# One transformer layer with compressed and causal attention, convolution and MLP

A Trainium2 kernel in Tile, and a series of changes to it. Each change is traced through the code, then its result is given.

The kernel runs one layer for 512 tokens: normalisation, query, key and value products, three gated attention branches, a gated convolution, an output projection and an MLP. `Weights` streams chunks of `flat` through three raw buffers and splits each into a high part `w_hi` and a low part `w_lo`, four slots per tag, so that `mm3` forms a product from three matmuls. `tile_t` and `kv_gemm` walk the chunks by the running index `ci`, and each of their steps calls `slot`, which first issues the entries of `due` that have come due and then at most the head of `items`. In this way the attention work is interleaved with the long weight products. The framework tracks reads and writes of each tile in the order in which the code issues them and places the waits between engines.

## The inputs

The reference program's inputs, by name, type and shape:

~~~text
x: float32 [1, 512, 1024]
norm1_g: float32 [1, 1024]
w_in: float32 [1, 1024, 6424]
q_norm_g: float32 [1, 64]
k_norm_g: float32 [1, 3, 64]
cmp_pos_k: float32 [1, 32, 64]
cmp_pos_v: float32 [1, 32, 64]
w_cmp_k: float32 [1, 2048, 64]
w_cmp_v: float32 [1, 2048, 64]
conv_w: float32 [1, 3, 1024]
w_branch_a: float32 [1, 512, 1024]
w_branch_b: float32 [1, 1024, 1024]
w_out: float32 [1, 1024, 1024]
norm2_g: float32 [1, 1024]
w_up: float32 [1, 1024, 4096]
w_down: float32 [1, 4096, 1024]
~~~

## The kernel

This version passes the check below.

~~~python
from contextlib import ExitStack
import concourse.bass as bass
import concourse.tile as tile
from concourse import mybir
F32 = mybir.dt.float32
F32R = mybir.dt.float32r
AF = mybir.ActivationFunctionType
ALU = mybir.AluOpType
AX = mybir.AxisListType
PSUM = bass.MemoryType.PSUM
P = 128
S = 512
DM = 1024
NH = 8
HD = 64
NT = S // P
NKO = DM // P
NFF = 4 * DM // P
EPS = 1e-6
NEG = -1.0e30
WMAX = 1024
Q0, KC0, VC0, KS0, VS0, KW0, VW0, G0 = 0, 512, 640, 768, 896, 1024, 1152, 1280
CB0, CC0, CX0, GA0, GB0 = 1304, 2328, 3352, 4376, 5400
C_POSK, C_POSV, C_GQ, C_GK, C_CW = 0, 16, 32, 33, 36
C_QS, C_SL, C_ID, C_DD, C_DC, C_MK = 60, 68, 76, 204, 716, 844
C_ALL = 972
class Weights:
    def __init__(self, nc, raw, hl, flat, sizes):
        self.nc, self.raw, self.hl, self.flat = nc, raw, hl, flat
        self.sizes = sizes
        self.offs = [0]
        for n in sizes:
            self.offs.append(self.offs[-1] + P * n)
        self.loaded = {}
        self.parts = {}
        self.nl = 0
        self.step = 0
        self.ns = 0
    def load_to(self, i):
        while self.nl <= min(i, len(self.sizes) - 1):
            k, n = self.nl, self.sizes[self.nl]
            t = self.raw.tile([P, WMAX], F32, name="w_raw", tag="w_raw")
            src = self.flat[self.offs[k] : self.offs[k] + P * n].rearrange("(p n) -> p n", p=P)
            self.nc.sync.dma_start(t[:, :n], src)
            self.loaded[k] = t
            self.nl += 1
    def split_step(self):
        nc, k = self.nc, self.ns
        if k >= len(self.sizes):
            return
        n = self.sizes[k]
        if self.step == 0:
            self.load_to(k)
            hi = self.hl.tile([P, WMAX], F32R, name="w_hi", tag="w_hi")
            lo = self.hl.tile([P, WMAX], F32R, name="w_lo", tag="w_lo")
            self.parts[k] = (hi, lo)
        hi, lo = self.parts[k]
        t = self.loaded[k]
        v = slice(0, n // 2) if self.step < 2 else slice(n // 2, n)
        if self.step % 2 == 0:
            nc.scalar.activation(hi[:, v], t[:, v], AF.Copy)
        else:
            nc.vector.tensor_tensor(lo[:, v], t[:, v], hi[:, v].bitcast(F32), ALU.subtract)
        self.step = (self.step + 1) % 4
        if self.step == 0:
            self.loaded.pop(k)
            self.ns += 1
            self.load_to(self.ns + 2)
    def split_to(self, i):
        while self.ns <= min(i, len(self.sizes) - 1):
            self.split_step()
    def get(self, i):
        self.split_to(i)
        return self.parts[i]
def layer(tc, flat, sizes, x, cst, wck, wcv, g1, g2, out):
    nc = tc.nc
    top = ExitStack()
    def pool(name, bufs=1, psum=False, side=None):
        kw = dict(name=name, bufs=bufs, reuse_waits="tile")
        if psum:
            kw["space"] = PSUM
        if side:
            kw["side"] = side
        es = ExitStack()
        p = es.enter_context(tc.tile_pool(**kw))
        return p, es.close
    top.enter_context(tc.manual_schedule())
    cp, close_cp = pool("cp")
    wraw, close_wraw = pool("wraw", 3)
    whl, close_whl = pool("whl", 4)
    xtp, close_xtp = pool("xtp")
    qkv, close_qkv = pool("qkv")
    sp, close_sp = pool("sp", side="right")
    pre, close_pre = pool("pre")
    ps_t, close_ps_t = pool("ps_t", 2, psum=True, side="left")
    ps_tr, close_ps_tr = pool("ps_tr", 2, psum=True, side="left")
    ps_acc, close_ps_acc = pool("ps_acc0", 4, psum=True, side="left")
    W = Weights(nc, wraw, whl, flat, sizes)
    xs = [sp.tile([P, DM], F32, name=f"x{c}") for c in range(NT)]
    g1b = sp.tile([P, DM], F32, name="g1b")
    cs = cp.tile([P, C_ALL], F32, name="cs")
    warm = cp.tile([P, 1], F32, name="warm")
    nc.vector.memset(warm, 1.0)
    nc.scalar.activation(warm, warm, AF.Sqrt)
    def load_x(c):
        nc.sync.dma_start(xs[c], x[c * P : (c + 1) * P, :])
    for b in range(2):
        nc.sync.dma_start(xs[0][:, b * 512 : b * 512 + 512], x[0:P, b * 512 : b * 512 + 512])
    nc.sync.dma_start(g1b, g1.partition_broadcast(P))
    nc.scalar.dma_start(cs[:, C_ID : C_ID + P], cst[:, C_ID : C_ID + P])
    W.load_to(1)
    load_x(1)
    W.load_to(2)
    wck_t = pre.tile([P, 16, HD], F32, name="wck_t")
    wcv_t = pre.tile([P, 16, HD], F32, name="wcv_t")
    ident = cs[:, C_ID : C_ID + P]
    junk = sp.tile([P, DM], F32, name="junk")
    st1 = cp.tile([P, NT], F32, name="st1")
    xh = xtp.tile([P, NKO, S], F32R, name="xh")
    xl = xtp.tile([P, NKO, S], F32R, name="xl")
    def rms_scale(dst, ss, n):
        nc.vector.tensor_scalar(dst, ss, 1.0 / n, EPS, op0=ALU.mult, op1=ALU.add)
        nc.scalar.activation(dst, dst, AF.Sqrt)
        nc.vector.reciprocal(dst, dst)
    def norm_chunk(c):
        ss = st1[:, c : c + 1]
        if c == 0:
            nc.scalar.activation(junk[:, :512], xs[c][:, :512], AF.Square, accum_out=ss)
            nc.vector.tensor_tensor_reduce(
                junk[:, 512:], xs[c][:, 512:], xs[c][:, 512:], 1.0, 0.0,
                op0=ALU.mult, op1=ALU.add, accum_out=warm,
            )
            nc.vector.tensor_tensor(ss, ss, warm, ALU.add)
        else:
            nc.scalar.activation(junk, xs[c], AF.Square, accum_out=ss)
        rms_scale(ss, ss, DM)
        for b in range(2):
            v = slice(b * 512, b * 512 + 512)
            nc.vector.scalar_tensor_tensor(
                xs[c][:, v], xs[c][:, v], ss, g1b[:, v], op0=ALU.mult, op1=ALU.mult
            )
    def transpose_chunk(psp, src, hi, lo, c):
        for kk in range(2):
            pt = psp.tile([P, 4, P], F32, name="ptr", tag="tr")
            for k in range(4):
                ko = 4 * kk + k
                nc.tensor.transpose(pt[:, k, :], src[:, ko * P : (ko + 1) * P], ident)
            h = hi[:, 4 * kk : 4 * kk + 4, c * P : (c + 1) * P]
            nc.scalar.activation(h, pt, AF.Copy)
            nc.vector.tensor_tensor(
                lo[:, 4 * kk : 4 * kk + 4, c * P : (c + 1) * P], pt, h.bitcast(F32), ALU.subtract
            )
    def mm3(ps, a, b, start, stop):
        nc.tensor.matmul(ps, a[0], b[0], start=start, stop=False)
        nc.tensor.matmul(ps, a[0], b[1], start=False, stop=False)
        nc.tensor.matmul(ps, a[1], b[0], start=False, stop=stop)
    q_sb = pre.tile([P, NT, 512], F32, name="q_sb")
    q_ss = cp.tile([P, NT, NH], F32, name="q_ss")
    sq = pre.tile([P, 512], F32, name="sq")
    norm_chunk(0)
    W.split_to(0)
    transpose_chunk(ps_tr, xs[0], xh, xl, 0)
    load_x(2)
    load_x(3)
    nc.sync.dma_start(cs[:, :C_ID], cst[:, :C_ID])
    nc.sync.dma_start(cs[:, C_ID + P :], cst[:, C_ID + P :])
    nc.sync.dma_start(wck_t, wck.rearrange("p (l e) -> p l e", e=HD))
    nc.sync.dma_start(wcv_t, wcv.rearrange("p (l e) -> p l e", e=HD))
    W.split_to(1)
    norm_chunk(1)
    W.split_to(3)
    def xpart(ko, c):
        t = slice(c * P, (c + 1) * P)
        return xh[:, ko, t], xl[:, ko, t]
    for c in range(NT):
        ps = ps_acc.tile([P, 512], F32, name="acc", tag="acc")
        for kp in range(4):
            hi, lo = W.get(kp)
            for k in range(2):
                ko = 2 * kp + k
                w = slice(k * 512, (k + 1) * 512)
                mm3(ps, xpart(ko, c), (hi[:, w], lo[:, w]), ko == 0, ko == NKO - 1)
            if kp == 1 and c + 1 < NT:
                transpose_chunk(ps_tr, xs[c + 1], xh, xl, c + 1)
                if c + 2 < NT:
                    norm_chunk(c + 2)
            if c == NT - 1 and kp < 3:
                W.split_to(4 + kp)
        nc.scalar.activation(q_sb[:, c, :], ps, AF.Copy)
        nc.scalar.activation(sq, ps, AF.Square)
        nc.vector.tensor_reduce(
            q_ss[:, c, :], sq.rearrange("p (h d) -> p h d", d=HD), AX.X, ALU.add
        )
    rms_scale(q_ss, q_ss, HD)
    for c in range(NT):
        v = q_sb[:, c, :].rearrange("p (h d) -> p h d", d=HD)
        (nc.gpsimd if c % 2 else nc.vector).tensor_tensor(
            v, v, q_ss[:, c, :].unsqueeze(2).to_broadcast([P, NH, HD]), ALU.mult
        )
    close_sp()
    zp, close_zp = pool("zp", side="right")
    cvp, close_cvp = pool("cvp", 2, side="right")
    items = []
    pos = [0]
    due = []
    def later(k, fn):
        due.append((pos[0] + k, fn))
    def slot():
        pos[0] += 1
        for d in [d for d in due if d[0] <= pos[0]]:
            due.remove(d)
            d[1]()
        if items and items[0][0] <= pos[0]:
            items.pop(0)[1]()
    def drain():
        while items or due:
            slot()
    def tile_t(ci, rhs, nko, psp, tag="acc"):
        ps = psp.tile([P, S], F32, name="acc", tag=tag)
        tile_t_into(ps, ci, rhs, nko)
        return ps
    def tile_t_into(ps, ci, rhs, nko, n0=0, n1=S, ahead=2):
        hi, lo = W.get(ci)
        for ko in range(nko):
            w = slice(ko * P, (ko + 1) * P)
            mm3(
                ps[:, n0:n1],
                (hi[:, w], lo[:, w]),
                (rhs[0][:, ko, n0:n1], rhs[1][:, ko, n0:n1]),
                ko == 0,
                ko == nko - 1,
            )
            if W.ns <= ci + ahead and ko % 2 == 0:
                W.split_step()
            slot()
        W.split_to(ci + ahead)
    KAB = {}
    for nm in ("ka", "kb", "va", "vb"):
        KAB[nm] = pre.tile([P, 8, 2, 32], F32, name=nm)
        if nm[1] == "b":
            nc.gpsimd.memset(KAB[nm][:, :, :, 31:32], 0.0)
    def cmp_rows(ps, nm, cpos):
        k = 0
        for half, ab in enumerate("ab"):
            dst = KAB[nm + ab]
            n = 32 - half
            for g in range(2):
                for par in range(2):
                    o = slice(par * HD, (par + 1) * HD)
                    src = ps[g * HD : (g + 1) * HD, :].rearrange(
                        "d (c l two) -> d two l c", two=2, l=8
                    )[:, par, :, half:]
                    pp = cs[o, cpos + 8 * half : cpos + 8 * half + 8]
                    k += 1
                    later(k // 2, lambda d=dst[o, :, g, 0:n], src=src, pp=pp, n=n: nc.vector.tensor_tensor(
                        d, src, pp.unsqueeze(2).to_broadcast([HD, 8, n]), ALU.add
                    ))
    ci = 4
    ps = tile_t(ci, (xh, xl), NKO, ps_t)
    ci += 1
    cmp_rows(ps, "k", C_POSK)
    kn = pre.tile([P, NT, 4, 2, HD], F32, name="kn")
    k_ss = cp.tile([P, NT, 4], F32, name="k_ss")
    gates = cp.tile([P, NT, 24], F32, name="gates")
    V = qkv.tile([P, NT, 4, 2, HD], F32R, name="V")
    KS1 = [qkv.tile([P, S], F32R, name=f"KS1_{i}") for i in range(4)]
    KS2 = [qkv.tile([P, S], F32R, name=f"KS2_{i}") for i in range(4)]
    QS = [qkv.tile([P, S], F32R, name=f"QS_{h}") for h in range(NH)]
    gq8 = cp.tile([P, NH], F32, name="gq8")
    nc.vector.tensor_scalar(
        gq8, cs[:, C_QS : C_QS + NH], cs[:, C_GQ : C_GQ + 1], None, op0=ALU.mult
    )
    def q_item(hp):
        pt = ps_tr.tile([P, 4, P], F32, name="ptr", tag="tr")
        for c in range(NT):
            nc.tensor.transpose(pt[:, c, :], q_sb[:, c, hp * P : (hp + 1) * P], ident)
        flat_pt = pt.rearrange("p c t -> p (c t)")
        for e in range(2):
            h = 2 * hp + e
            a, b = slice(e * HD, (e + 1) * HD), slice((1 - e) * HD, (2 - e) * HD)
            sc = gq8[a, h : h + 1]
            nc.scalar.activation(QS[h][a, :], flat_pt[a, :], AF.Copy, scale=sc)
            nc.vector.scalar_tensor_tensor(
                QS[h][b, :], flat_pt[a, :], sc, QS[h][a, :].bitcast(F32),
                op0=ALU.mult, op1=ALU.subtract,
            )
    def k_item(i):
        pt = ps_tr.tile([P, 4, P], F32, name="ptr", tag="tr")
        for c in range(NT):
            nc.tensor.transpose(
                pt[:, c, :], kn[:, c, i, :, :].rearrange("p a d -> p (a d)"), ident
            )
        flat_pt = pt.rearrange("p c t -> p (c t)")
        sc = cs[:, C_GK + 1 + i // 2 : C_GK + 2 + i // 2]
        nc.scalar.activation(KS1[i], flat_pt, AF.Copy, scale=sc)
        nc.vector.scalar_tensor_tensor(
            KS2[i], flat_pt, sc, KS1[i].bitcast(F32), op0=ALU.mult, op1=ALU.subtract
        )
    kcn = cp.tile([64, 2, HD], F32, name="kcn")
    vcn = cp.tile([64, 2, HD], F32R, name="vcn")
    kc_ss = cp.tile([64, 1], F32, name="kc_ss")
    KC = qkv.tile([P, 2, 2, 32], F32R, name="KC")
    VC = qkv.tile([P, 2, 2, HD], F32R, name="VC")
    def compress(ps, nm, w):
        for l in range(16):
            src = KAB[nm + "ab"[l // 8]][:, l % 8, :, :].rearrange("p g c -> p (g c)")
            nc.tensor.matmul(ps, src, w[:, l, :], start=(l == 0), stop=(l == 15))
    def cmp_k():
        ps = ps_tr.tile([P, S], F32, name="ptr", tag="tr")
        compress(ps[:64, :HD], "k", wck_t)
        nc.scalar.activation(kcn[:, 0, :], ps[:64, :HD], AF.Square, accum_out=kc_ss)
        rms_scale(kc_ss, kc_ss, HD)
        for a in range(2):
            nc.vector.tensor_scalar(kcn[:, a, :], ps[:64, :HD], kc_ss, None, op0=ALU.mult)
    def cmp_v():
        ps = ps_tr.tile([P, S], F32, name="ptr", tag="tr")
        compress(ps[:64, :HD], "v", wcv_t)
        nc.scalar.activation(vcn[:, 0, :], ps[:64, :HD], AF.Copy)
        nc.vector.tensor_tensor(
            vcn[:, 1, :], ps[:64, :HD], vcn[:, 0, :].bitcast(F32), ALU.subtract
        )
        for g in range(2):
            for r in range(4):
                dst = VC[32 * r : 32 * r + 32, g, :, :]
                src = vcn[32 * g : 32 * g + 32, :, :].bitcast(F32)
                if r % 2:
                    nc.vector.tensor_copy(dst, src)
                else:
                    nc.scalar.activation(dst, src, AF.Copy)
    def cmp_kt():
        pt = ps_tr.tile([P, 4, P], F32, name="ptr", tag="tr")
        nc.tensor.transpose(pt[:, 0, :64], kcn.rearrange("p a d -> p (a d)"), ident[:64, :64])
        sc = cs[:, C_GK : C_GK + 1]
        src = pt[:, 0, :64].rearrange("p (g c) -> p g c", g=2)
        nc.scalar.activation(KC[:, :, 0, :], src, AF.Copy, scale=sc)
        nc.vector.scalar_tensor_tensor(
            KC[:, :, 1, :], src, sc, KC[:, :, 0, :].bitcast(F32), op0=ALU.mult, op1=ALU.subtract
        )
    def kv_gemm(ci):
        acc = [ps_acc.tile([P, 512], F32, name="acc", tag="acc") for _ in range(NT)]
        for kp in range(4):
            hi, lo = W.get(ci + kp)
            W.split_to(ci + kp + 2)
            for k in range(2):
                ko = 2 * kp + k
                w = slice(k * 268, (k + 1) * 268)
                for c in range(NT):
                    mm3(acc[c][:, :268], xpart(ko, c), (hi[:, w], lo[:, w]), ko == 0, ko == NKO - 1)
                slot()
        return acc
    p0 = pos[0]
    for hp in range(4):
        items.append((p0 + 1 + 2 * hp, lambda hp=hp: q_item(hp)))
    items.append((p0 + 11, cmp_k))
    items.append((p0 + 23, cmp_kt))
    acc = kv_gemm(ci)
    ci += 4
    for c in range(NT):
        kraw = acc[c][:, :256].rearrange("p (b d) -> p b d", d=HD)
        nc.scalar.activation(sq[:, :256], acc[c][:, :256], AF.Square)
        nc.scalar.activation(kn[:, c, :, 0, :], kraw, AF.Copy)
        nc.scalar.activation(gates[:, c, 0:12], acc[c][:, 256:268], AF.Copy)
        nc.vector.tensor_reduce(
            k_ss[:, c, :], sq[:, :256].rearrange("p (b d) -> p b d", d=HD), AX.X, ALU.add
        )
    rms_scale(k_ss, k_ss, HD)
    for c in range(NT):
        r = k_ss[:, c, :].unsqueeze(2).to_broadcast([P, 4, HD])
        nc.vector.tensor_tensor(kn[:, c, :, 1, :], kn[:, c, :, 0, :], r, ALU.mult)
        nc.gpsimd.tensor_tensor(kn[:, c, :, 0, :], kn[:, c, :, 0, :], r, ALU.mult)
    ps = tile_t(ci, (xh, xl), NKO, ps_t)
    ci += 1
    cmp_rows(ps, "v", C_POSV)
    kt = items.pop()
    for i in range(4):
        items.append((p0 + 16 + 2 * i, lambda i=i: k_item(i)))
    items.append(kt)
    items.append((p0 + 24, cmp_v))
    acc = kv_gemm(ci)
    ci += 4
    for c in range(NT):
        vraw = acc[c][:, :256].rearrange("p (b d) -> p b d", d=HD)
        nc.scalar.activation(gates[:, c, 12:24], acc[c][:, 256:268], AF.Copy)
        nc.scalar.activation(V[:, c, :, 0, :], vraw, AF.Copy)
        nc.vector.tensor_tensor(
            V[:, c, :, 1, :], vraw, V[:, c, :, 0, :].bitcast(F32), ALU.subtract
        )
    drain()
    close_ps_acc()
    close_pre()
    ps_sc, close_ps_sc = pool("ps_sc", 3, psum=True, side="left")
    ps_pv, close_ps_pv = pool("ps_pv", 1, psum=True, side="left")
    ap, close_ap = pool("att")
    pcs = [ap.tile([P, NH, 32], F32, name=f"pc{c}") for c in range(NT)]
    pct = [[ap.tile([P, S], F32R, name=f"pct{g}{i}") for i in range(2)] for g in range(2)]
    pbuf = [
        [ap.tile([P, P * (c + 1)], F32, name=f"p{b}_{c}") for c in range(NT)] for b in range(2)
    ]
    ptb = [[ap.tile([P, 1408], F32R, name=f"pt{b}{i}") for i in range(2)] for b in range(2)]
    for t in ptb[0] + ptb[1]:
        nc.gpsimd.memset(t[:, 0:P].bitcast(F32), 0.0)
    nc.scalar.activation(gates, gates, AF.Exp, scale=-1.0)
    nc.vector.tensor_scalar(gates, gates, 1.0, None, op0=ALU.add)
    nc.vector.reciprocal(gates, gates)
    cst_s = cp.tile([P, NT, NH], F32, name="cst_s")
    def cmp_scores(c):
        t = slice(c * P, (c + 1) * P)
        ps = ps_sc.tile([P, NH, 2, 32], F32, name="scc", tag="sc")
        for h in range(NH):
            g = h // 4
            nc.tensor.matmul(
                ps[:, h, :, :], QS[h][:, t], KC[:, g, :, :].rearrange("p a c -> p (a c)"),
                start=True, stop=True,
            )
        pc = pcs[c]
        s = cst_s[:, c, :]
        dc = cs[:, C_DC + 32 * c : C_DC + 32 * c + 32].unsqueeze(1).to_broadcast([P, NH, 32])
        mk = cs[:, C_MK + 32 * c : C_MK + 32 * c + 32].unsqueeze(1).to_broadcast([P, NH, 32])
        sl = cs[:, C_SL : C_SL + NH].unsqueeze(2).to_broadcast([P, NH, 32])
        sb = s.unsqueeze(2).to_broadcast([P, NH, 32])
        nc.vector.tensor_tensor(pc, ps[:, :, 0, :], dc, ALU.add)
        nc.vector.tensor_tensor(pc, ps[:, :, 1, :], pc, ALU.add)
        nc.vector.tensor_reduce(s, pc, AX.X, ALU.max)
        nc.gpsimd.tensor_tensor(pc, pc, sb, ALU.subtract)
        nc.gpsimd.tensor_tensor(pc, pc, sl, ALU.mult)
        def second():
            nc.scalar.activation(pc, pc, AF.Exp)
            nc.gpsimd.tensor_tensor(pc, pc, mk, ALU.mult)
        def third():
            nc.vector.tensor_reduce(s, pc, AX.X, ALU.add)
            nc.vector.tensor_scalar(s, s, 1.0e-30, None, op0=ALU.max)
            nc.vector.reciprocal(s, s)
            nc.vector.tensor_tensor(s, s, gates[:, c, 0:NH], ALU.mult)
            nc.gpsimd.tensor_tensor(pc, pc, sb, ALU.mult)
        later(3, second)
        later(6, third)
    def cmp_pt(g):
        pt = ps_tr.tile([P, 4, P], F32, name="ptr", tag="tr")
        for c in range(NT):
            nc.tensor.transpose(
                pt[:, c, :], pcs[c][:, 4 * g : 4 * g + 4, :].rearrange("p r c -> p (r c)"), ident
            )
        flat_pt = pt.rearrange("p c t -> p (c t)")
        hi, lo = pct[g]
        nc.scalar.activation(hi, flat_pt, AF.Copy)
        nc.vector.tensor_tensor(lo, flat_pt, hi.bitcast(F32), ALU.subtract)
    units = [(h, br) for h in range(NH) for br in range(2)]
    nst = cp.tile([P, 2, 2, NT], F32, name="nst")
    oT = zp.tile([P, 4, S], F32, name="oT")
    pv_now = [None]
    def u_scores(u, c):
        h, br = units[u]
        i = br * 2 + h // 4
        p = pbuf[u % 2]
        mn, sm = nst[:, u % 2, 0, :], nst[:, u % 2, 1, :]
        n = P * (c + 1)
        nn = max(n, 256)
        t = slice(c * P, (c + 1) * P)
        ps = ps_sc.tile([P, S], F32, name="sc", tag="sc")
        nc.tensor.matmul(ps[:, :nn], QS[h][:, t], KS1[i][:, :nn], start=True, stop=False)
        nc.tensor.matmul(ps[:, :nn], QS[h][:, t], KS2[i][:, :nn], start=False, stop=True)
        dd = cs[:, C_DD + S - n : C_DD + S]
        nc.vector.tensor_tensor_reduce(
            p[c], ps[:, :n], dd, -(2.0 ** -(h + 1)), 3.0e38,
            op0=ALU.add, op1=ALU.min, accum_out=mn[:, c : c + 1],
        )
        def expo():
            nc.scalar.activation(
                p[c], p[c], AF.Exp, scale=-1.0, bias=mn[:, c : c + 1], accum_out=sm[:, c : c + 1]
            )
        def norm():
            r = sm[:, c : c + 2]
            nc.vector.tensor_scalar(r, r, 1.0e-30, None, op0=ALU.max)
            nc.vector.reciprocal(r, r)
            nc.vector.tensor_tensor(r, r, gates[:, c : c + 2, (br + 1) * NH + h], ALU.mult)
            for k in (c + 1, c):
                nc.gpsimd.tensor_scalar(
                    p[k], p[k], sm[:, k : k + 1], 1.0, op0=ALU.mult, op1=ALU.mult
                )
        later(1, expo)
        if c % 2 == 0:
            later(3, norm)
    PT_AT = {3: 128, 2: 256, 1: 512, 0: 896}
    def u_trans(u, grp):
        p = pbuf[u % 2]
        pth, ptl = ptb[u % 2]
        pt = ps_tr.tile([P, S], F32, name="ptu", tag="tr")
        n = 0
        for j in grp:
            for c in range(j, NT):
                nc.tensor.transpose(pt[:, n : n + P], p[c][:, j * P : (j + 1) * P], ident)
                n += P
        at = slice(PT_AT[grp[0]], PT_AT[grp[0]] + n)
        nc.scalar.activation(pth[:, at], pt[:, :n], AF.Copy)
        later(1, lambda: nc.vector.tensor_tensor(
            ptl[:, at], pt[:, :n], pth[:, at].bitcast(F32), ALU.subtract
        ))
    def u_pv(u, js):
        h, br = units[u]
        g = h // 4
        pth, ptl = ptb[u % 2]
        if br == 0 and js[0] == 0:
            pv_now[0] = ps_pv.tile([P, S], F32, name="pv", tag="pv")
        pv = pv_now[0]
        for j in js:
            at, q0 = (0, 256) if j == 3 else (PT_AT[j], j * P)
            w = S - q0
            v = V[:, j, br * 2 + g, :, :].rearrange("p a d -> p (a d)")
            nc.tensor.matmul(
                pv[:, q0:], v, pth[:, at : at + w], start=(br == 0 and j == 0), stop=False
            )
            nc.tensor.matmul(
                pv[:HD, q0:], v[:, :HD], ptl[:, at : at + w], start=False, stop=False
            )
    def u_fin(u):
        h = units[u][0]
        g, r = h // 4, h % 4
        pv = pv_now[0]
        rr = slice(32 * r, 32 * r + 32)
        v = VC[rr, g, :, :].rearrange("p a d -> p (a d)")
        chi, clo = pct[g]
        nc.tensor.matmul(pv[:HD, :], v[:, :HD], clo[rr, :], start=False, stop=False)
        nc.tensor.matmul(pv, v, chi[rr, :], start=False, stop=True)
        up = cvp.tile([HD, S], F32, name="pv_up", tag="pv_up", bufs=1)
        nc.scalar.activation(up, pv[HD:, :], AF.Copy)
        nc.vector.tensor_tensor(
            oT[(h % 2) * HD : (h % 2 + 1) * HD, h // 2, :], pv[:HD, :], up, ALU.add
        )
    nu = len(units)
    seq = []
    for u in range(nu + 2):
        s = [lambda c=c, u=u: u_scores(u, c) for c in (3, 2, 1, 0)] if u < nu else []
        t, f = [], []
        if 1 <= u <= nu:
            t = [lambda g=g, v=u - 1: u_trans(v, g) for g in ((3, 2), (1,), (0,))]
        if u >= 2:
            f = [lambda j=j, v=u - 2: u_pv(v, j) for j in ((0, 1), (2, 3))]
            if units[u - 2][1]:
                f.append(lambda v=u - 2: u_fin(v))
        for k in range(4):
            seq += s[k : k + 1]
            if k:
                seq += t[k - 1 : k]
            if u < 2 and k % 2:
                seq.append(lambda c=2 * u + k // 2: cmp_scores(c))
        seq += f[:2]
        if u == 3:
            seq += [lambda g=g: cmp_pt(g) for g in range(2)]
        seq += f[2:]
    step = (3 * NKO * NKO - 14) / len(seq)
    items.extend((pos[0] + 5 + int(i * step), x) for i, x in enumerate(seq))
    z = zp.tile([P, NKO, S], F32, name="z")
    us = [cvp.tile([P, S + 2], F32, name=f"u{b}", bufs=1) for b in range(2)]
    for u in us:
        nc.gpsimd.memset(u[:, 0:2], 0.0)
    for j in range(NKO):
        u = us[j % 2]
        cw = [cs[:, C_CW + 3 * j + k : C_CW + 3 * j + k + 1] for k in range(3)]
        c_sb = cvp.tile([P, S], F32, name="c_sb", tag="c_sb", bufs=1)
        y = cvp.tile([P, S], F32, name="y", tag="y", bufs=1)
        ps_c = tile_t(ci, (xh, xl), NKO, ps_t)
        later(1, lambda c_sb=c_sb, ps=ps_c: nc.scalar.activation(c_sb, ps, AF.Copy))
        ps_x = tile_t(ci + 1, (xh, xl), NKO, ps_t)
        def conv_u(u=u, y=y, c_sb=c_sb, ps=ps_x, cw=cw):
            nc.vector.tensor_tensor(u[:, 2:], ps, c_sb, ALU.mult)
            nc.gpsimd.tensor_scalar(y, u[:, 2:], cw[2], 1.0, op0=ALU.mult, op1=ALU.mult)
        def conv_y(k, u=u, y=y, cw=cw):
            nc.vector.scalar_tensor_tensor(
                y, u[:, k : k + S], cw[k], y, op0=ALU.mult, op1=ALU.add
            )
        later(1, conv_u)
        later(4, lambda f=conv_y: f(1))
        later(6, lambda f=conv_y: f(0))
        ps_b = tile_t(ci + 2, (xh, xl), NKO, ps_t)
        later(1, lambda j=j, y=y, ps=ps_b: nc.vector.tensor_tensor(z[:, j, :], ps, y, ALU.mult))
        ci += 3
    drain()
    for f in (close_ps_pv, close_ps_sc, close_ap, close_cvp, close_qkv):
        f()
    bp, close_bp = pool("bp")
    zh = bp.tile([P, NKO, S], F32R, name="zh")
    zl = bp.tile([P, NKO, S], F32R, name="zl")
    oh = bp.tile([P, 4, S], F32R, name="oh")
    ol = bp.tile([P, 4, S], F32R, name="ol")
    mp, close_mp = pool("mp", side="right")
    mh = mp.tile([P, NKO, S], F32R, name="mh")
    ml = mp.tile([P, NKO, S], F32R, name="ml")
    gp, close_gp = pool("gp", 2)
    def split(hi, lo, src):
        nc.scalar.activation(hi, src, AF.Copy)
        nc.vector.tensor_tensor(lo, src, hi.bitcast(F32), ALU.subtract)
    for n in range(NKO):
        sg = []
        for i in range(2):
            ps = tile_t(ci, (xh, xl), NKO, ps_t)
            s = gp.tile([P, S], F32, name=f"sg{i}", tag=f"sg{i}")
            nc.scalar.activation(s, ps, AF.Sigmoid)
            sg.append(s)
            ci += 1
            if n == 0 and i == 0:
                for k in range(4):
                    split(oh[:, k, :], ol[:, k, :], oT[:, k, :])
            if n == 0 and i == 1:
                for k in range(NKO):
                    split(zh[:, k, :], zl[:, k, :], z[:, k, :])
        ps = tile_t(ci, (oh, ol), 4, ps_t)
        nc.vector.tensor_tensor(sg[0], ps, sg[0], ALU.mult)
        ps = tile_t(ci + 1, (zh, zl), NKO, ps_t)
        nc.vector.tensor_tensor(sg[1], ps, sg[1], ALU.mult)
        nc.vector.tensor_tensor(sg[0], sg[0], sg[1], ALU.add)
        split(mh[:, n, :], ml[:, n, :], sg[0])
        ci += 2
    for f in (close_gp, close_bp, close_xtp):
        f()
    hp_, close_hp = pool("hp")
    hh = hp_.tile([P, NKO, S], F32R, name="hh")
    hl = hp_.tile([P, NKO, S], F32R, name="hl")
    x1 = [hp_.tile([P, DM], F32, name=f"x1_{c}") for c in range(NT)]
    np_, close_np = pool("np")
    g2b = np_.tile([P, DM], F32, name="g2b")
    junk2 = np_.tile([P, 512], F32, name="junk2")
    hn = [np_.tile([P, DM], F32, name=f"hn{b}") for b in range(2)]
    st2 = cp.tile([P, NT, 2], F32, name="st2")
    for c in range(NT):
        nc.scalar.dma_start(x1[c], x[c * P : (c + 1) * P, :])
    nc.scalar.dma_start(g2b, g2.partition_broadcast(P))
    ps_acc, close_ps_acc = pool("ps_acc3", 4, psum=True, side="left")
    def part(t, ko, c):
        s = slice(c * P, (c + 1) * P)
        return t[0][:, ko, s], t[1][:, ko, s]
    def res_add(c, nh, ps):
        v = x1[c][:, nh * 512 : (nh + 1) * 512]
        nc.vector.tensor_tensor(v, ps, v, ALU.add)
        return v
    def tok_gemm(ci, act, koff, after, tok_outer):
        if not tok_outer:
            acc = [ps_acc.tile([P, 512], F32, name="acc", tag="acc") for _ in range(NT)]
            for kp in range(4):
                hi, lo = W.get(ci + kp)
                W.split_to(ci + kp + 2)
                for k in range(2):
                    ko = 2 * kp + k
                    w = slice(k * 512, (k + 1) * 512)
                    for c in range(NT):
                        mm3(acc[c], part(act, koff + ko, c), (hi[:, w], lo[:, w]),
                            ko == 0, ko == NKO - 1)
                        if ko == NKO - 1:
                            after(c, acc[c])
        else:
            for c in range(NT):
                ps = ps_acc.tile([P, 512], F32, name="acc", tag="acc")
                for kp in range(4):
                    hi, lo = W.get(ci + kp)
                    for k in range(2):
                        ko = 2 * kp + k
                        w = slice(k * 512, (k + 1) * 512)
                        mm3(ps, part(act, koff + ko, c), (hi[:, w], lo[:, w]),
                            ko == 0, ko == NKO - 1)
                    if c == NT - 1:
                        W.split_to(ci + 4 + kp)
                after(c, ps)
    def o_first(c, ps):
        v = res_add(c, 0, ps)
        nc.scalar.activation(junk2, v, AF.Square, accum_out=st2[:, c, 0:1])
    def o_second(c, ps):
        v = res_add(c, 1, ps)
        nc.scalar.activation(junk2, v, AF.Square, accum_out=st2[:, c, 1:2])
        r = st2[:, c, 0:1]
        nc.vector.tensor_tensor(r, r, st2[:, c, 1:2], ALU.add)
        rms_scale(r, r, DM)
        nc.vector.scalar_tensor_tensor(hn[c % 2], x1[c], r, g2b, op0=ALU.mult, op1=ALU.mult)
        if c > 0:
            transpose_chunk(ps_tr, hn[(c - 1) % 2], hh, hl, c - 1)
    tok_gemm(ci, (mh, ml), 0, o_first, False)
    tok_gemm(ci + 4, (mh, ml), 0, o_second, True)
    ci += 8
    close_mp()
    close_zp()
    up, close_up = pool("up", 2)
    rp, close_rp = pool("rp", 2)
    def new_act():
        return (
            up.tile([P, NKO, S], F32R, name="uh", tag="uh"),
            up.tile([P, NKO, S], F32R, name="ul", tag="ul"),
        )
    def act_evac(ps, act, f):
        r = rp.tile([P, S], F32, name="r", tag="r")
        nc.scalar.activation(r, ps, AF.Relu)
        nc.vector.scalar_tensor_tensor(r, ps, 0.0, r, op0=ALU.max, op1=ALU.mult)
        split(act[0][:, f, :], act[1][:, f, :], r)
    def up_group(ci, act, f0=0):
        for f in range(f0, 8):
            act_evac(tile_t(ci + f, (hh, hl), NKO, ps_t), act, f)
    act = new_act()
    pss = [ps_acc.tile([P, S], F32, name="acc", tag="acc") for _ in range(4)]
    for half in range(2):
        for f in range(4):
            tile_t_into(
                pss[f], ci + f, (hh, hl), NKO, n0=256 * half, n1=256 * half + 256, ahead=0
            )
            if half:
                W.split_to(ci + 4 + f)
                act_evac(pss[f], act, f)
        if half == 0:
            transpose_chunk(ps_tr, hn[(NT - 1) % 2], hh, hl, NT - 1)
    up_group(ci, act, 4)
    ci += 8
    def add_evac(nh):
        def f(c, ps):
            res_add(c, nh, ps)
        return f
    def out_evac(nh):
        def f(c, ps):
            v = res_add(c, nh, ps)
            nc.sync.dma_start(out[c * P : (c + 1) * P, nh * 512 : (nh + 1) * 512], v)
        return f
    for g in range(4):
        nxt = None
        if g < 3:
            nxt = new_act()
            up_group(ci, nxt)
            ci += 8
        for nh in range(2):
            last = g == 3
            tok_gemm(ci, act, 0, (out_evac if last else add_evac)(nh), last and nh == 1)
            ci += 4
        act = nxt
    for f in (close_rp, close_up, close_np, close_hp, close_ps_acc, close_ps_tr, close_ps_t, close_whl, close_wraw, close_cp):
        f()
    top.close()
def _chunks(w_in, w_a, w_b, w_out, w_up, w_down):
    import numpy as np
    out = []
    def add(m):
        k, n = m.shape
        out.append(np.ascontiguousarray(m.reshape(k // P, P, n).transpose(1, 0, 2)).reshape(P, -1))
    def cols(w, c0, n=P):
        return w[:, c0 : c0 + n]
    for kp in range(4):
        add(w_in[256 * kp : 256 * kp + 256, Q0 : Q0 + 512])
    for c0, a, b, g in ((KC0, KS0, KW0, G0), (VC0, VS0, VW0, G0 + 12)):
        add(cols(w_in, c0))
        m = np.concatenate([cols(w_in, a), cols(w_in, b), cols(w_in, g, 12)], axis=1)
        for kp in range(4):
            add(m[256 * kp : 256 * kp + 256])
    for j in range(NKO):
        for c0 in (CC0, CX0, CB0):
            add(cols(w_in, c0 + j * P))
    for n in range(NKO):
        add(cols(w_in, GA0 + n * P))
        add(cols(w_in, GB0 + n * P))
        add(cols(w_a, n * P))
        add(cols(w_b, n * P))
    for nh in range(2):
        for kp in range(4):
            add(w_out[256 * kp : 256 * kp + 256, 512 * nh : 512 * nh + 512])
    def up(g):
        for f in range(8):
            add(cols(w_up, (8 * g + f) * P))
    def down(g):
        for nh in range(2):
            for kp in range(4):
                r0 = g * DM + 256 * kp
                add(w_down[r0 : r0 + 256, 512 * nh : 512 * nh + 512])
    up(0)
    for g in range(4):
        if g < 3:
            up(g + 1)
        down(g)
    sizes = [a.shape[1] for a in out]
    return np.concatenate([a.reshape(-1) for a in out]), sizes
def _constants():
    import numpy as np
    f = np.float32
    h = np.arange(NH)
    qs = np.broadcast_to(2.0 ** (h - 2.0), (P, NH)).astype(f)
    sl = np.broadcast_to(2.0 ** -(h + 1.0), (P, NH)).astype(f)
    p = np.arange(P)[:, None]
    c = np.arange(S)[None, :]
    dist = p - (c - 384)
    dd = np.where(dist >= 0, -dist, NEG).astype(f)
    t = np.arange(NT)[None, :, None] * P + np.arange(P)[:, None, None]
    cb = np.arange(32)[None, None, :]
    dist = t - (cb * 16 + 31)
    ok = (dist >= 0) & (cb < 31)
    dc = np.where(ok, -dist, NEG).astype(f).reshape(P, -1)
    mk = ok.astype(f).reshape(P, -1)
    return qs, sl, np.eye(P, dtype=f), dd, dc, mk
def kernel(**inputs):
    import numpy as np
    import concourse.bacc as bacc
    from concourse.bass_utils import run_bass_kernel_spmd
    a = {k: np.asarray(v) for k, v in inputs.items()}
    flat, sizes = _chunks(
        a["w_in"][0], a["w_branch_a"][0], a["w_branch_b"][0], a["w_out"][0], a["w_up"][0], a["w_down"][0]
    )
    def pos(m):
        return m.reshape(16, 2, HD).transpose(1, 2, 0).reshape(P, 16)
    def wc(m):
        return np.ascontiguousarray(m.reshape(16, P, HD).transpose(1, 0, 2)).reshape(P, 16 * HD)
    gq = np.tile(a["q_norm_g"][0], 2).reshape(P, 1)
    gk = np.tile(a["k_norm_g"][0].T, (2, 1))
    cw = a["conv_w"][0].reshape(3, NKO, P).transpose(2, 1, 0).reshape(P, 24)
    cst = np.concatenate(
        [pos(a["cmp_pos_k"][0]), pos(a["cmp_pos_v"][0]), gq, gk, cw, *_constants()], axis=1
    )
    assert cst.shape == (P, C_ALL)
    arrays = {
        "w_flat": flat,
        "x_in": np.ascontiguousarray(a["x"][0]),
        "cst": np.ascontiguousarray(cst),
        "wck": wc(a["w_cmp_k"][0]),
        "wcv": wc(a["w_cmp_v"][0]),
        "g1": np.ascontiguousarray(a["norm1_g"][0]),
        "g2": np.ascontiguousarray(a["norm2_g"][0]),
    }
    nc = bacc.Bacc("TRN2", target_bir_lowering=False, num_devices=1)
    t = {k: nc.dram_tensor(k, v.shape, F32, kind="ExternalInput").ap() for k, v in arrays.items()}
    out = nc.dram_tensor("y_out", (S, DM), F32, kind="ExternalOutput").ap()
    with tile.TileContext(nc) as tc:
        layer(tc, t["w_flat"], sizes, t["x_in"], t["cst"], t["wck"], t["wcv"], t["g1"], t["g2"], out)
    r = run_bass_kernel_spmd(nc, [arrays], core_ids=[0])
    return r.results[0]["y_out"].reshape(1, S, DM)
~~~

## The check

Each version is built for the chip and then run in the instruction-level simulator with its race detector on. The run must end, and the outputs must be finite and agree with the reference within bounds. A version can fail by a data race (a PSUM bank conflict among them), a semaphore race, a deadlock, NaN or inf, wrong values, a read of memory that it has not written, or a refusal by the build. The simulator fills memory that was never written with NaN and refuses most reads of bytes that still belong to an earlier tile. Tile gives a tile its slot at its first write; tiles of one tag take their slots in the order in which the code first writes them, while other ready work may be reordered; a deadlock over slots is found when the kernel is built.

## Change 1, to the kernel above

~~~diff
--- before.py
+++ after.py
@@ -738,8 +738,9 @@
         return w[:, c0 : c0 + n]
     for kp in range(4):
         add(w_in[256 * kp : 256 * kp + 256, Q0 : Q0 + 512])
-    for c0, a, b, g in ((KC0, KS0, KW0, G0), (VC0, VS0, VW0, G0 + 12)):
-        add(cols(w_in, c0))
+    add(cols(w_in, KC0))
+    add(cols(w_in, VC0))
+    for a, b, g in ((KS0, KW0, G0), (VS0, VW0, G0 + 12)):
         m = np.concatenate([cols(w_in, a), cols(w_in, b), cols(w_in, g, 12)], axis=1)
         for kp in range(4):
             add(m[256 * kp : 256 * kp + 256])
~~~

The change packs the `KC0` and `VC0` column chunks next to each other in `_chunks`, ahead of the eight chunks of the two concatenated key and value matrices. Two things are to be checked: whether every `w_hi` and `w_lo` column that `tile_t` reads was written by that chunk's split, and whether the chunk at each index in `flat` is the one that `layer` fetches there.

`tile_t_into` reads `hi[:, w]` with `w = slice(ko * P, (ko + 1) * P)` for eight values of `ko`, which is columns 0 to 1023, while `split_step` writes only the `n` columns of its chunk. In `layer`, `ci` is 4 for the first `tile_t`, 5 to 8 for `kv_gemm` and 9 for the second `tile_t`. The new packing makes chunk 9 the last key piece, 2 × 268 = 536 columns wide. At `ko` = 4 the first matmul reads columns 512 to 639, and chunk 9's split wrote none from 536 on. Chunks 0 to 3, live together, had filled all four `w_hi` slots with 1024 columns, so those bytes still belong to an earlier `w_hi`.

Index 4 still holds `KC0`. Index 5 now holds `VC0`, yet `kv_gemm` takes it as the first key piece. Its 1024 columns cover the 536 read, so this second fault gives only wrong products, visible when outputs are compared. The read at chunk 9 is refused before any output is compared; on a chip it would multiply by stale weights.

Verdict: it reads memory that it has not written, or goes out of bounds.

Result: the version read memory that it had not written, or went out of bounds.

~~~text
RuntimeError: Attempt to read data for sbuf tensor w_hi_538 (id: 82) accessed memory that's potentially conflicting with
  - w_hi_341 (line 54, 
~~~

## Change 2, to the kernel above

~~~diff
--- before.py
+++ after.py
@@ -367,24 +367,22 @@
     for c in range(NT):
         r = k_ss[:, c, :].unsqueeze(2).to_broadcast([P, 4, HD])
         nc.vector.tensor_tensor(kn[:, c, :, 1, :], kn[:, c, :, 0, :], r, ALU.mult)
-        nc.gpsimd.tensor_tensor(kn[:, c, :, 0, :], kn[:, c, :, 0, :], r, ALU.mult)
+        nc.vector.tensor_tensor(kn[:, c, :, 0, :], kn[:, c, :, 0, :], r, ALU.mult)
     ps = tile_t(ci, (xh, xl), NKO, ps_t)
     ci += 1
     cmp_rows(ps, "v", C_POSV)
-    kt = items.pop()
     for i in range(4):
-        items.append((p0 + 16 + 2 * i, lambda i=i: k_item(i)))
-    items.append(kt)
-    items.append((p0 + 24, cmp_v))
+        items.append((p0 + 12, lambda i=i: k_item(i)))
+    items.append((p0 + 22, cmp_v))
     acc = kv_gemm(ci)
     ci += 4
     for c in range(NT):
         vraw = acc[c][:, :256].rearrange("p (b d) -> p b d", d=HD)
-        nc.scalar.activation(gates[:, c, 12:24], acc[c][:, 256:268], AF.Copy)
         nc.scalar.activation(V[:, c, :, 0, :], vraw, AF.Copy)
         nc.vector.tensor_tensor(
             V[:, c, :, 1, :], vraw, V[:, c, :, 0, :].bitcast(F32), ALU.subtract
         )
+        nc.scalar.activation(gates[:, c, 12:24], acc[c][:, 256:268], AF.Copy)
     drain()
     close_ps_acc()
     close_pre()
~~~

The change moves one `kn` multiply to the vector engine, queues `k_item` and `cmp_v` behind `cmp_kt` with new slot numbers, and copies the second half of `gates` after `V`. Two things are to be checked: whether every `k_item` and `cmp_v` is issued before `close_pre` ends `kn` and `KAB`, and whether `kn[:, c, :, 0, :]` is read unscaled before its in-place multiply.

`slot` issues at most one head of `items` per call, and `cmp_kt` at `p0 + 23` now stays ahead of the four `k_item` calls and `cmp_v`. The first `kv_gemm`, the second `tile_t` and the second `kv_gemm` make eight calls each and reach `p0 + 24`. So `cmp_kt` goes at `p0 + 23` and `k_item(0)` at `p0 + 24`. `drain` loops `while items or due`, which issues the other three at 25 to 27 and `cmp_v` at 28. `close_pre()` stands after `drain()`, so `kn` and `KAB` are live for all of them.

For each `c`, the multiply into `kn[:, c, :, 1, :]` is issued first and reads `kn[:, c, :, 0, :]`; the in-place multiply of that half follows on the same engine. The framework records the write after the read, so half 1 is formed from unscaled values. The in-place multiply uses one access pattern for input and output. `k_item` reads both halves after these writes.

The moved `gates` copy still precedes `drain()` and reads `acc[c]` columns 256 to 267, which the 268-column matmuls wrote.

Verdict: it passes the check.

Result: the version passed the check.

## Change 3, to the kernel above

~~~diff
--- before.py
+++ after.py
@@ -371,11 +371,9 @@
     ps = tile_t(ci, (xh, xl), NKO, ps_t)
     ci += 1
     cmp_rows(ps, "v", C_POSV)
-    kt = items.pop()
     for i in range(4):
         items.append((p0 + 16 + 2 * i, lambda i=i: k_item(i)))
-    items.append(kt)
-    items.append((p0 + 24, cmp_v))
+    items.append((p0 + 23, cmp_v))
     acc = kv_gemm(ci)
     ci += 4
     for c in range(NT):
~~~

The change leaves `cmp_kt` at its place in `items`, so the `k_item` calls and `cmp_v` queue behind it, and sets the slot number of `cmp_v` to `p0 + 23`. Two things are to be checked: whether all `cmp_rows` additions into `va` and `vb` are issued before `cmp_v` reads them, and whether the items held behind `cmp_kt` are all issued before `close_pre`.

`cmp_rows(ps, "v", C_POSV)` runs when `pos[0]` is `p0 + 16`: eight slots from the first `kv_gemm` and eight from `tile_t`. It queues eight additions with delays `k // 2` of 0, 1, 1, 2, 2, 3, 3 and 4, so the last falls due at `p0 + 20`. `slot` issues due entries before it looks at `items`. `cmp_v` carries `p0 + 23` but stands behind `cmp_kt` and four `k_item` calls, and one item goes per slot. `cmp_kt` takes `p0 + 23`, the `k_item` calls 24 to 27, and `cmp_v` 28. All additions into `va` and `vb` are therefore recorded before the matmuls of `compress` read them. Column 31 of `vb` was set by the earlier `memset`.

The second `kv_gemm` ends at `p0 + 24`, with three `k_item` calls and `cmp_v` still queued. `drain()` repeats `slot` `while items or due`, so four more calls empty the list. `close_ps_acc()` and `close_pre()` come after it. `kn`, `va`, `vb` and `wcv_t` in `pre` are thus live for every item held behind `cmp_kt`.

Verdict: it passes the check.

Result: the version passed the check.
